# A change to a kernel

A Trainium2 kernel in raw Bass. Each change is traced through the code before it is run; then its result is given, and at the end why.

## The inputs

From the reference program:

~~~python
D_MODEL = 1024
BATCH = 1
SEQ = 1024
DEPTH = 2
N_ATTN_HEADS = 4
QK_NOPE_DIM = 128
QK_ROPE_DIM = 64
QK_HEAD_DIM = QK_NOPE_DIM + QK_ROPE_DIM
V_HEAD_DIM = 128
Q_RANK = 256
KV_RANK = 128
ATTN_WIDTH = N_ATTN_HEADS * V_HEAD_DIM
ROPE_THETA = 10000.0
Q_BLOCK = 128
CONV_CH = 512
CONV_WIDTH = 31
CONV_PAD = CONV_WIDTH // 2
D_MIX = ATTN_WIDTH + CONV_CH
IN_WIDTH = Q_RANK + KV_RANK + QK_ROPE_DIM + 2 * CONV_CH
N_EXPERTS = 16
CAPACITY_FACTOR = 2
EXPERT_FF = 1024
N_MOD = 6
EPS = 1e-6
DEPTH_2 = 1
HEAD_DIM = 64
D_A = D_MODEL // 4
D_B = 3 * D_MODEL // 8
D_C = 3 * D_MODEL // 8
D_MIX_2 = D_A + D_B + D_C
N_HEADS_A = D_A // HEAD_DIM
N_BLOCKS_B = D_B // HEAD_DIM
N_HEADS_C = D_C // HEAD_DIM
CHUNK = 128
CONV_B = 4
LRU_C = 8.0
LORA_W = 64
LORA_A = 64
LORA_G = 128
D_FF = 2816
CONV_FF = 3
LN_EPS = 1e-5
GN_EPS = 64e-5
P_A = 2 * D_A
P_B = 2 * D_B
P_C = 3 * D_C + LORA_W + LORA_A + LORA_G
P_IN = P_A + P_B + P_C
_first_inputs = second_inputs
_drawn_inputs = setup_inputs
def setup_inputs(seed=0):
    out = dict(first_inputs(seed))
    for name, value in second_inputs(seed + 1).items():
        if name != "x":
            out[name + "_2"] = value
    return out
def setup_inputs(seed=0):
    import zlib
    import numpy as np
    out = dict(_drawn_inputs(seed))
    spreads = {}
    factors = {'q_latent_g': 8.0,
     'q_head_g': 8.0,
     'k_head_g': 7.7,
     'conv_b': 3.987,
     'conv_norm_b': 7.432,
     'rwkv_k_k_2': 5.958,
     'rwkv_ln_w_2': 2.809,
     'rwkv_ln_b_2': 2.916}
    for name, (base, spread) in spreads.items():
        noise = np.random.default_rng([zlib.crc32(name.encode()), seed]).standard_normal(out[name].shape)
        drawn = base * np.exp(spread * noise) if base else spread * noise
        out[name] = __import__('jax').numpy.asarray(drawn.astype(out[name].dtype))
    for name, factor in factors.items():
        out[name] = (out[name] * factor).astype(out[name].dtype)
    return out
~~~

## The kernel

This version passes the check below. Parts that the changes do not touch are left out, as marked.

~~~python
import math
from contextlib import ExitStack, contextmanager
import numpy as np
import concourse.bass as bass
from concourse import mybir
F32 = mybir.dt.float32
BF16 = mybir.dt.bfloat16
I32 = mybir.dt.int32
U32 = mybir.dt.uint32
ALU = mybir.AluOpType
ACT = mybir.ActivationFunctionType
AX_X = mybir.AxisListType.X
P = 128
S = 1024
D = 1024
KD = D // P
HALF = 512
NH = S // HALF
# ... lines 19 to 21 left out
HEADS, NOPE, ROPE, VD = 4, 128, 64, 128
# ... lines 23 to 25 left out
PAD = TAPS // 2
KC = CONV_CH // P
IN1 = Q_RANK + KV_RANK + ROPE + 2 * CONV_CH
QT = S // P
N_EXP, FF = 16, 1024
CAP = 2 * S // N_EXP
TOP8 = CAP // 8
ROPE_THETA = 10000.0
HD = 64
# ... lines 35 to 45 left out
def columns(fields):
    at, n = {}, 0
    for name, k in fields:
        at[name] = n
# ... lines 50 to 94 left out
def stage(nc, *names):
    with ExitStack() as held:
        sems = [held.enter_context(nc.semaphore(n)) for n in names]
        yield sems
        nc.clear_and_free_semaphores(sems)
        nc.all_engine_barrier()
class Core:
    def __init__(self, nc, ctx):
        def sb(name, shape, dt=F32):
            return ctx.enter_context(nc.sbuf_tensor(name, shape, dt, allow_name_mangling=True))
# ... lines 105 to 117 left out
        self.ps = ctx.enter_context(nc.psum_tensor("ps", [P, 8, HALF], F32))
    def c(self, name, n=1, rows=P):
        return self.con[0:rows, CON[name]:CON[name] + n]
# ... lines 121 to 126 left out
class Modulation:
    GATES = (2, 5)
    def __init__(self, core, b, which, w, bias, b_row, rows, slots, accs, sems):
        self.core, self.nc, self.b, self.which = core, core.nc, b, which
        self.w, self.bias, self.b_row, self.rows, self.slots, self.accs = w, bias, b_row, rows, slots, accs
        self.landed = sems[:len(slots)]
        self.added, self.summed, self.kept, self.bias_loaded = sems[len(slots):len(slots) + 4]
# ... lines 134 to 164 left out
        nc, core, acc = self.nc, self.core, self.accs[i % len(self.accs)]
        pe.wait_ge(self.added, KD * (i + 1))
        if self.rows[i] in self.GATES:
# ... lines 168 to 175 left out
        nc, core, v = self.nc, self.core, self.rows[i]
# ... lines 177 to 184 left out
def begin(core, a, mod, load_entry):
# ... lines 186 to 258 left out
def scale_row(core, dve, x, t, dest, rooted, inverted, normed):
# ... lines 260 to 263 left out
    nc.vector.tensor_scalar(dest, x[:, t, :], core.squares[:, t:t + 1], None, ALU.mult).then_inc(normed, 1)
def turn_half(core, pe, half, n_rows, banks, normed, kept_act, kept_dve, turned):
    nc = core.nc
    pe.wait_ge(normed, 4 * half + 4)
    for k in range(KD):
        n = KD * half + k
        if n >= len(banks):
            had = n - len(banks)
            pe.wait_ge(kept_dve if had % 2 else kept_act, had // 2 + 1)
# ... lines 273 to 284 left out
def keep_half_dve(core, dve, half, banks, shift_at, turned, kept_dve):
    nc = core.nc
    for k in range(1, KD, 2):
        n = KD * half + k
        dve.wait_ge(turned, n + 1)
        nc.vector.tensor_scalar(core.h[:, k, half * HALF:(half + 1) * HALF], core.ps[:, banks[n % len(banks)], :],
                                core.gain[:, k:k + 1], core.mod[:, shift_at + k:shift_at + k + 1],
                                ALU.mult, ALU.add).then_inc(kept_dve, 1)
LAT = Q_RANK + KV_RANK + ROPE
N_UNITS = HEADS * QT
A_SIZE, B_SIZE, C_SIZE = 11776, 8192, 9472
class Arenas:
    def __init__(self, nc, ctx):
        def sb(name, shape):
            return ctx.enter_context(nc.sbuf_tensor(name, shape, F32, allow_name_mangling=True))
        self.a, self.b, self.c = sb("arena_a", [P, A_SIZE]), sb("arena_b", [P, B_SIZE]), sb("arena_c", [P, C_SIZE])
        self.y = sb("y", [P, KC + 1, S + 2 * PAD])
# ... lines 302 to 304 left out
    def conv(self, j):
        return self.y[:, j, 0:S]
def carve(arena):
    at = [0]
    def take(*shape):
        n = math.prod(shape)
        out = arena[:, at[0]:at[0] + n]
        at[0] += n
        if len(shape) == 2:
# ... lines 314 to 323 stand in the diff
        sp.dma_start(ar.x[:, t, :], x_in[t * P:(t + 1) * P, :]).then_inc(landed[t], 16)
    def conv(j, sem):
        for at in (LAT + CONV_CH + j * P, LAT + j * P):
            sp.dma_start(ar.w_in[:, :, at:at + P], w_k[:, :, at:at + P]).then_inc(sem, 16)
# ... lines 328 to 338 stand in the diff
    conv(3, c3)
    sp.dma_start(wq, a["w_uq"][l].rearrange("(k p) n -> p k n", p=P)).then_inc(att, 16)
    sp.dma_start(wkv, a["w_ukv"][l]).then_inc(att, 16)
    sp.dma_start(core.rope_gains[:], a["rope_gains"][l].partition_broadcast(P)).then_inc(att, 16)
def mix_one(core, ar, a, l, x_in, entry, w_out_landed, mod, loaded_before):
    nc = core.nc
    scale = 1.0 / math.sqrt(QKD)
    x_landed, (w_c0, w_c1, w_lat, w_c2, w_c3, w_att) = entry[:QT], entry[QT:]
    w_conv = [w_c0, w_c1, w_c2, w_c3]
    banks = (4, 5, 6, 7)
    take = carve(ar.c)
    cqT, ckvT = take(2, S), take(S)
    wq, wkv = take(2, HEADS, QKD), take(HEADS, NOPE + VD)
    lat = take(2, Q_RANK + KV_RANK)
    kr, krr, m1, m2 = (take(QT, ROPE) for _ in range(4))
    cosg, sing = (take(QT, 2, ROPE // 2) for _ in range(2))
    junk = ar.c[:, 0:D]
# ... lines 356 to 362 stand in the diff
    take = carve(ar.a)
    probs, probsT = take(2, S), take(2, QT, HALF)
    take = carve(ar.b)
    kT, v = take(HEADS, S), take(QT, HEADS * VD)
    x, y, ps, h = ar.x, ar.y, core.ps, core.h
    hr = ROPE // 2
    n_taps = TAPS * KC
    ring = (4, 5, 0, 1, 2, 3)
    V_, K_, R_, Q_ = range(4)
    with ExitStack() as held, stage(
            nc, "gained", "squared", "rooted", "inverted", "normed", "turned", "kept_act", "kept_dve", "produced",
# ... lines 374 to 398 stand in the diff
                    for n in range(mod.n_pieces):
                        mod.load(sp, n)
                sp.wait_ge(made, 4 * QT)
                sp.wait_ge(q_mult, 2 * QT)
                sp.wait_ge(k_scaled, 2 * QT)
                w_k = a["w_out"][l].rearrange("(k p) n -> p k n", p=P)
                for i, sem in enumerate(w_out_landed):
                    sp.dma_start(ar.w_out[:, 2 * i:2 * i + 2, :], w_k[:, 2 * i:2 * i + 2, :]).then_inc(sem, 16)
            @block.tensor
            def _(pe):
                def conv(j, halves, gate_bank, value_bank):
                    for bank, col in ((gate_bank, LAT + CONV_CH + j * P), (value_bank, LAT + j * P)):
                        for i in halves:
                            for k in range(KD):
                                last = nc.tensor.matmul(ps[:, bank + i, :], ar.w_in[:, k, col:col + P],
                                                        h[:, k, i * HALF:(i + 1) * HALF], start=(k == 0), stop=(k == KD - 1))
                        if halves[-1] == 1:
                            last.then_inc(produced, 1)
                def latents(t):
                    if t >= 2:
                        pe.wait_ge(lat_scaled, 3 * (t - 1))
                    for k in range(KD):
                        last = nc.tensor.matmul(ps[:, t % 2, 0:LAT], h[:, k, t * P:(t + 1) * P], ar.w_in[:, k, 0:LAT],
# ... lines 422 to 450 left out
                conv(2, (0, 1), 4, 6)
# ... lines 452 to 454 left out
                conv(3, (0, 1), 0, 2)
# ... lines 456 to 464 left out
                def free(n):
                    t, i = divmod(n - len(ring), 4)
                    if n < len(ring):
                        if n == 2:
                            pe.wait_ge(gated, 4)
                    elif i == V_:
                        pe.wait_ge(v_kept, t + 1)
                    elif i == K_:
                        pe.wait_ge(k_kept, t + 1)
                    elif i == R_:
# ... lines 475 to 485 stand in the diff
                    else:
                        for k in range(2):
                            if i == R_:
                                last = nc.tensor.matmul(out[:, 0:HEADS * ROPE], cqT[:, k, cols], wq[:, k, :, NOPE:],
                                                        start=(k == 0), stop=(k == 1))
# ... lines 491 to 537 stand in the diff
                    pe.wait_ge(probs_scaled, u + 1)
                    if u:
                        pe.wait_ge(turned_kept, 2 * u)
                    for k in range(QT):
                        last = nc.tensor.transpose(ps[:, 4 + k // 4, (k % 4) * P:(k % 4 + 1) * P],
                                                   probs[:, u % 2, k * P:(k + 1) * P], core.c("ident", P))
# ... lines 544 to 551 left out
                    for k in (2 * i, 2 * i + 1):
                        last = nc.tensor.matmul(ps[:, 6 + b % 2, :], v[:, k, m * VD:(m + 1) * VD], probsT[:, b % 2, k, :],
                                                start=(k == 0), stop=(k == QT - 1))
                    if i == 3:
                        last.then_inc(out_ready, 1)
                pe.wait_ge(v_kept, QT)
# ... lines 558 to 563 stand in the diff
                        scores(u + 1)
                    if u >= 4:
                        weigh(u // 4 - 1, u % 4)
                    turn(u)
                for i in range(4):
                    weigh(N_UNITS // 4 - 1, i)
            @block.scalar
            def _(act):
                for half in range(NH):
# ... lines 573 to 600 left out
                def keep_latents(t):
                    act.wait_ge(lat_turned, t + 1)
                    b = 2 + t % 2
                    for k, (dest, g) in enumerate(((cqT[:, 0], core.p1("q_latent_g", 0)), (cqT[:, 1], core.p1("q_latent_g", 1)),
                                                   (ckvT, core.p1("kv_latent_g")))):
                        nc.scalar.activation(dest[:, t * P:(t + 1) * P], ps[:, b, k * P:(k + 1) * P], ACT.Copy,
# ... lines 607 to 610 left out
                    square_latents(t)
                    if t:
                        keep_latents(t - 1)
                keep_latents(QT - 1)
                sigmoid(2)
# ... lines 616 to 660 stand in the diff
                def exponentials(u):
                    m, t = divmod(u, QT)
                    act.wait_ge(shift_ready, u + 1)
                    if u >= 2:
                        act.wait_ge(probs_turned, 2 * (u - 1))
                    b = 2 * (u % 2)
                    nc.scalar.activation(probs[:, u % 2, :], flat(ps[:, b:b + 2, :]), ACT.Exp, bias=shift[:, u:u + 1],
                                         scale=q_inv[:, t, m:m + 1], accum_out=total[:, u:u + 1]).then_inc(probs_ready, 1)
                def keep_turned(u):
# ... lines 670 to 672 left out
                    for i in range(2):
                        act.wait_ge(probs_turned, 2 * u + i + 1)
                        nc.scalar.activation(probsT[:, b % 2, 4 * i:4 * i + 4, t * P:(t + 1) * P],
                                             ps[:, 4 + i, :].rearrange("p (k n) -> p k n", k=4), ACT.Copy).then_inc(turned_kept, 1)
                def keep_out(b):
                    m, half = divmod(b, 2)
                    act.wait_ge(out_ready, b + 1)
                    nc.scalar.activation(h[:, m, half * HALF:(half + 1) * HALF], ps[:, 6 + b % 2, :], ACT.Copy).then_inc(out_kept, 1)
# ... lines 681 to 689 left out
            def _(dve):
                done, pieces = [0], [0]
                def tap():
                    j, t = divmod(done[0], TAPS)
                    acc, src = ar.conv(j), y[:, j + 1, t:t + S]
# ... lines 695 to 716 left out
                def gate(j):
# ... lines 718 to 720 left out
                    dest = y[:, j + 1, PAD:PAD + S]
                    nc.vector.tensor_tensor(dest, dest, flat(ps[:, b:b + 2, :]), ALU.mult).then_inc(gated, 1)
# ... lines 723 to 747 left out
                for part in range(2):
                    g = core.rope_gains[:, part * hr:(part + 1) * hr].unsqueeze(1).to_broadcast([P, QT, hr])
                    nc.vector.tensor_tensor(cosg[:, :, part, :], core.cos[:], g, ALU.mult).then_inc(tabled, 1)
                    nc.vector.tensor_tensor(sing[:, :, part, :], core.sin[:], g, ALU.mult).then_inc(tabled, 1)
# ... lines 752 to 759 left out
                nc.vector.tensor_tensor(kr[:], kr[:], core.rope_gains[:, ROPE:].unsqueeze(1).to_broadcast([P, QT, ROPE]),
                                        ALU.mult).then_inc(kr_part, 1)
                dve.wait_ge(kr_part, 2)
                for part in range(2):
                    cols = slice(part * hr, (part + 1) * hr)
                    nc.vector.tensor_tensor(m1[:, :, cols], kr[:, :, cols], core.cos[:], ALU.mult).then_inc(kr_part, 1)
                    nc.vector.tensor_tensor(m2[:, :, cols], kr[:, :, cols], core.sin[:], ALU.mult).then_inc(kr_part, 1)
                dve.wait_ge(kr_part, 6)
                nc.vector.tensor_tensor(krr[:, :, 0:hr], m1[:, :, 0:hr], m2[:, :, hr:], ALU.subtract).then_inc(kr_ready, 1)
                nc.vector.tensor_tensor(krr[:, :, hr:], m1[:, :, hr:], m2[:, :, 0:hr], ALU.add).then_inc(kr_ready, 1)
# ... lines 770 to 774 left out
                gate(3)
                if mod is not None:
                    mod.keep(dve, 0, 4)
                    mod.keep(dve, 1, 6)
                    mod.keep(dve, 2, 0)
# ... lines 780 to 831 stand in the diff
                nc.vector.tensor_scalar(q_inv[:], q_inv[:], scale, None, ALU.mult).then_inc(scales, 1)
                dve.wait_ge(scales, 3)
                for u in range(N_UNITS):
                    m, t = divmod(u, QT)
                    b = 2 * (u % 2)
                    dve.wait_ge(scores_ready, u + 1)
                    nc.vector.tensor_reduce(peak[:, u:u + 1], flat(ps[:, b:b + 2, :]), AX_X, ALU.max).then_inc(peak_found, 1)
                    dve.wait_ge(peak_found, u + 1)
                    nc.vector.scalar_tensor_tensor(shift[:, u:u + 1], peak[:, u:u + 1], -1.0, q_inv[:, t, m:m + 1],
                                                   ALU.mult, ALU.mult).then_inc(shift_ready, 1)
# ... lines 842 to 851 left out
def out_projection_one(core, ar, a, l, w_landed, x_in, x_rows, n_rows_out):
# ... lines 853 to 858 left out
    ps, h, ws = core.ps, core.h, ar.w_out
    logits = ps[:, 7, 0:QT * N_EXP].rearrange("p (t e) -> p t e", t=QT)
    take = carve(ar.a)
# ... lines 862 to 864 left out
    with ExitStack() as held, stage(nc, "r_loaded", "grouped", "weighed", "added", "gained", "squared", "rooted", "inverted", "normed",
# ... lines 866 to 872 left out
        def bank_of(what, n):
            return 6 + order.index((what, n)) % 2
        with nc.Block() as block:
            @block.sync
            def _(sp):
                sp.dma_start(x, x_in.rearrange("(t p) d -> p t d", p=P)).then_inc(x_loaded, 16)
# ... lines 879 to 886 left out
            def _(pe):
                def free(what, n):
                    i = order.index((what, n)) - 2
                    if i >= 0:
                        had, m = order[i]
                        if had == "f":
                            pe.wait_ge(ch_normed, m + 1)
                        else:
                            pe.wait_ge(ch_kept, m + 1)
# ... lines 896 to 909 left out
                def project(t, k):
                    src = h[:, k, :] if k < HEADS else ar.conv(k - HEADS)
# ... lines 912 to 985 left out
            def _(dve):
                def describe(t):
                    dve.wait_ge(ch_turned, t + 1)
                    nc.vector.bn_stats(stats[:, t, :], ps[:, bank_of("f", t), :]).then_inc(ch_stats, 1)
                    dve.wait_ge(ch_stats, t + 1)
                    nc.vector.bn_aggr(mv[:, t, :], stats[:, t, :]).then_inc(ch_aggr, 1)
                def normalise(t):
# ... lines 993 to 995 left out
                    nc.vector.tensor_scalar(ln[:, t, :], ps[:, bank_of("f", t), :], mv[:, t, 0:1], mv[:, t, 1:2],
                                            ALU.subtract, ALU.mult).then_inc(ch_normed, 1)
# ... lines 998 to 1024 left out
PIECES = 3 * PER
KPP = KD // PER
# ... lines 1027 to 1029 left out
def route(core, ring, landed, mats, idx, gate):
    nc = core.nc
    rows = 2 * N_EXP
    with ExitStack() as held, stage(
# ... lines 1034 to 1037 left out
        def sb(name, shape, dt=F32):
            return held.enter_context(nc.sbuf_tensor(name, shape, dt, allow_name_mangling=True))
# ... lines 1040 to 1046 left out
        at = sb("at", [rows, CAP], U32)
        lists = sb("lists", [P, 2, rows])
        first = sb("first", [P, N_EXP])
        gap = sb("gap", [P, N_EXP])
        ps = core.ps
# ... lines 1052 to 1054 left out
        with nc.Block() as block:
# ... lines 1056 to 1069 left out
                    last = nc.tensor.transpose(listsT[:, a, :], top[:, a, :], core.c("ident", rows, rows))
# ... lines 1071 to 1078 left out
            def _(dve):
                nc.vector.tensor_reduce(peak[:], logits, AX_X, ALU.max).then_inc(peak_found, 1)
                dve.wait_ge(peak_found, 1)
# ... lines 1082 to 1088 left out
                for a in range(2):
                    part = slice(4 * a, 4 * a + 4)
# ... lines 1091 to 1096 left out
                for r in range(TOP8):
                    src = affT[:] if r == 0 else left[:, (r - 1) % 2, :]
# ... lines 1099 to 1119 left out
def experts(core, ring, landed, mats, idx, gate, n_rows, x_rows, shift_at, mod, next_one):
# ... lines 1121 to 1138 left out
    with ExitStack() as held, stage(
# ... lines 1140 to 1146 left out
        ps = core.ps
        with nc.Block() as block:
# ... lines 1149 to 1188 left out
            def _(pe):
# ... lines 1190 to 1199 left out
                def product(e, m, lhs, bank):
                    for k in range(KD):
                        c = m * per + k // kp
                        if k % kp == 0:
                            pe.wait_ge(landed[c], 16 * (e + 1))
                        for i in range(2):
                            last = nc.tensor.matmul(ps[:, bank + i, :], lhs[:, k * P:(k + 1) * P],
                                                    ring[:, c, k % kp, i * HALF:(i + 1) * HALF],
                                                    start=(k == 0), stop=(k == KD - 1))
                        if k % kp == kp - 1:
                            last.then_inc(w_used, 1)
# ... lines 1211 to 1307 left out
QUARTER = S // 4
LEVELS = 5
DECAY = math.exp(-0.5)
class ArenaTwo:
    def __init__(self, core, ctx):
        nc = core.nc
        z = ctx.enter_context(nc.sbuf_tensor("arena_two", [P, 18432 + 4096 + 4096 + 3072 + 2048 + 4096 + 1216], F32))
        at = [0]
        def take(n):
            at[0] += n
            return z[:, at[0] - n:at[0]]
# ... lines 1319 to 1370 left out
def mix_two(core, z, a, x_in, w_out_landed):
    nc = core.nc
    h, ps = core.h, core.ps
# ... lines 1374 to 1398 left out
    with ExitStack() as held, stage(nc, *names) as sems, stage(nc, *chunk_names) as chunk_sems:
# ... lines 1400 to 1412 left out
        def pair_free(key):
            what, n = key
# ... lines 1415 to 1429 left out
        def bank_free(key):
            what, n = key[0], key[1]
# ... lines 1432 to 1451 left out
        def both(x):
# ... lines 1453 to 1461 left out
        with nc.Block() as block:
            @block.tensor
            def _(pe):
# ... lines 1465 to 1490 left out
                def decay_and_rate(q):
                    if q == 0:
                        pe.wait_ge(acted, 1)
                    for part, what in enumerate(("w", "a")):
                        rows = slice(part * HD, (part + 1) * HD)
# ... lines 1496 to 1610 left out
                        last = nc.tensor.transpose(out[:, q, :], src[:, q, :], core.c("ident", P))
# ... lines 1612 to 1656 left out
                def fill(i):
# ... lines 1658 to 1679 left out
                    qr, part = divmod(i - 6, 4)
# ... lines 1681 to 1727 left out
            def _(sp):
                w_k = a["w_in_2"].rearrange("(k p) n -> p k n", p=P)
                def rows(t):
                    sp.dma_start(z.x[:, t, :], x_in[t * P:(t + 1) * P, :]).then_inc(x_landed[t], 16)
# ... lines 1732 to 1803 left out
                            nc.gpsimd.tensor_tensor(mat[new % 2], all_q(core.c("ident", P)), mat[new % 2], ALU.subtract).then_inc(init, 1)
# ... lines 1805 to 1815 left out
            def _(act):
# ... lines 1817 to 1916 left out
                def fill(i):
# ... lines 1918 to 1925 left out
                    qr, part = divmod(i - 6, 4)
# ... lines 1927 to 1958 left out
            def _(dve):
# ... lines 1960 to 2019 left out
                def shift(i):
                    x, src, at = shifts[i], flat(pair(("shift", i))), mu_of[i]
# ... lines 2022 to 2114 left out
                def scale_out(qr):
                    cols = slice(qr * QUARTER, (qr + 1) * QUARTER)
# ... lines 2117 to 2124 left out
                def gate_out(qr):
                    cols = slice(qr * QUARTER, (qr + 1) * QUARTER)
# ... lines 2127 to 2154 left out
                def fill(i):
# ... lines 2156 to 2168 left out
                    qr, part = divmod(i - 6, 4)
# ... lines 2170 to 2176 left out
                def between(i, q):
                    qr, part = divmod(i - 6, 4)
# ... lines 2179 to 2210 left out
def out_projection_two(core, z, a, w_landed, x_in, x_rows):
# ... lines 2212 to 2217 left out
    with stage(nc, "grouped", "weighed", "added", "gained", "squared", "rooted", "inverted", "normed", "turned", "kept_act", "kept_dve",
               "x_loaded", "stored") as \
            (grouped, weighed, added, gained, squared, rooted, inverted, normed, turned, kept_act, kept_dve, x_loaded, stored):
        with nc.Block() as block:
            @block.sync
            def _(sp):
# ... lines 2224 to 2226 left out
                sp.dma_start(x, x_in.rearrange("(t p) d -> p t d", p=P)).then_inc(x_loaded, 16)
# ... lines 2228 to 2282 left out
def ffn_up(core, w, hid):
    nc = core.nc
    edge = CONV_FF - 1
    with ExitStack() as held, stage(nc, "w0", "w1", "edges", "product_ready", "gate_kept", "tapped", "silu_ready", "hid_made") as \
            (w0, w1, edges, product_ready, gate_kept, tapped, silu_ready, hid_made):
        def sb(name, shape):
            return held.enter_context(nc.sbuf_tensor(name, shape, F32, allow_name_mangling=True))
# ... lines 2290 to 2292 left out
        ps = core.ps
        landed = [w0, w1]
        w_k = w.rearrange("(k p) (a n) -> p k a n", p=P, a=2)
        with nc.Block() as block:
# ... lines 2297 to 2328 left out
            def _(act):
                def tile(j, i, b, first=False):
# ... lines 2331 to 2333 left out
                    nc.scalar.activation(g[:, edge:], flat(ps[:, 4 * b:4 * b + 2, :]), ACT.Copy).then_inc(gate_kept, 1)
# ... lines 2335 to 2357 left out
def ffn_down(core, w, hid, x_in, final_row, out):
    nc = core.nc
    groups = KF // 2
    with ExitStack() as held, stage(nc, *[f"w{i}" for i in range(groups)], "x_loaded", "row_loaded", "w_used", "grouped", "weighed", "added",
                                    "squared", "rooted", "inverted", "normed", "stored") as sems:
        landed = sems[:groups]
        x_loaded, row_loaded, w_used, grouped, weighed, added, squared, rooted, inverted, normed, stored = sems[groups:]
# ... lines 2365 to 2370 left out
        with nc.Block() as block:
            @block.sync
            def _(sp):
                sp.dma_start(x[:], x_in.rearrange("(t p) d -> p t d", p=P)).then_inc(x_loaded, 16)
                for half in range(NH):
                    for g in range(groups):
                        if half:
                            sp.wait_ge(w_used, g + 1)
                        sp.dma_start(ws[:, 2 * g:2 * g + 2, :],
                                     w_k[:, 2 * g:2 * g + 2, half * HALF:(half + 1) * HALF]).then_inc(landed[g], 16)
# ... lines 2381 to 2412 left out
            def _(dve):
# ... lines 2414 to 2421 left out
                for n in range(NH * QT):
                    half, t = divmod(n, QT)
                    cols = slice(half * HALF, (half + 1) * HALF)
# ... lines 2425 to 2430 left out
                    nc.vector.tensor_tensor(step[:, n % 2, :], core.ps[:, t, :], core.gate2[:, cols], ALU.mult).then_inc(weighed, 1)
                    dve.wait_ge(weighed, n + 1)
                    nc.vector.tensor_tensor(x[:, t, cols], x[:, t, cols], step[:, n % 2, :], ALU.add).then_inc(added, 1)
# ... lines 2434 to 2436 left out
def program(nc, a, out):
    n_rows = nc.dram_tensor("n_rows", (S, D), F32, kind="Internal").ap()
    x_rows = nc.dram_tensor("x_rows", (S, D), F32, kind="Internal").ap()
    with ExitStack() as ctx:
        core = Core(nc, ctx)
# ... lines 2442 to 2446 left out
def modulation_of(core, a, b, rows, slots, accs, sems):
    if b < DEPTH:
        return Modulation(core, b, 0, a["w_ada"][b], lambda v: core.p1("b_ada", v * KD, P, KD), a["b_ada_row"][b], rows, slots, accs, sems)
    return Modulation(core, b, 1, a["w_mod_2"], lambda v: core.p2("b_mod", v * KD, KD), a["b_mod_row"], rows, slots, accs, sems)
def block_one(core, a, l, x_in, n_rows, x_rows):
    nc = core.nc
    with ExitStack() as held:
        ar = Arenas(nc, held)
        entry = held.enter_context(stage(nc, *ENTRY))
        w_out_landed = held.enter_context(stage(nc, "wa", "wb", "wc", "wd"))
        mod = None
# ... lines 2458 to 2464 stand in the diff
        out_projection_one(core, ar, a, l, w_out_landed, x_in, x_rows, n_rows)
    mats = [a["w_gate"][l], a["w_up"][l], a["w_down"][l]]
    with ExitStack() as held:
        ring = held.enter_context(nc.sbuf_tensor("w_ring", [P, PIECES, KPP, FF], F32, allow_name_mangling=True))
        idx = held.enter_context(nc.sbuf_tensor("idx", [P, N_EXP], U32, allow_name_mangling=True))
# ... lines 2470 to 2472 left out
        sems = held.enter_context(stage(nc, *Modulation.names(4)))
        mod = modulation_of(core, a, l + 1, tuple(range(N_MOD)), [side[:, i, :] for i in range(4)], [side[:, 4 + i, :] for i in range(2)], sems)
# ... lines 2475 to 2477 left out
        route(core, ring, landed, mats, idx, gate)
        experts(core, ring, landed, mats, idx, gate, n_rows, x_rows, 3 * KD, mod, next_one)
def block_two(core, a, x_in, out):
    nc = core.nc
    with ExitStack() as held:
        z = ArenaTwo(core, held)
        w_landed = held.enter_context(stage(nc, "wa", "wb"))
        mix_two(core, z, a, x_in, w_landed)
        out_projection_two(core, z, a, w_landed, x_in, x_in)
    with nc.sbuf_tensor("ffn_hidden", [P, KF, S], F32) as hid:
        ffn_up(core, a["ffn_w_up_2"], hid)
        ffn_down(core, a["ffn_w_down_2"], hid, x_in, a["norm_final"], out)
# ... lines 2490 to 2492 left out
def lay_out(v):
    def cols(x):
# ... lines 2495 to 2521 left out
    for name in TWO:
        if name not in two:
            src = other.get(name)
            if src is None:
                src = v[name + "_2"] if name + "_2" in v else v["rwkv_" + name + "_2"]
# ... lines 2527 to 2545 left out
~~~

## The check

Each version is built for the chip and then run in the instruction-level simulator with its race detector on. The run must end, and the outputs must be finite and agree with the reference within bounds. A version can fail by a data race, a semaphore race, a deadlock, NaN or inf, wrong values, a read of memory that it has not written, or a refusal by the build. The simulator fills memory that was never written with NaN and refuses most reads of bytes that still belong to an earlier tile.

## Change 1, to the kernel above

~~~diff
--- before.py
+++ after.py
@@ -314,10 +314,19 @@
             return out.rearrange("p (a b) -> p a b", a=shape[0])
         if len(shape) == 3:
             return out.rearrange("p (a b c) -> p a b c", a=shape[0], b=shape[1])
+        if len(shape) == 4:
+            return out.rearrange("p (a b c d) -> p a b c d", a=shape[0], b=shape[1], c=shape[2])
         return out
     return take
+PREP = [t + i * QT // 2 for t in range(QT // 2) for i in range(2)]
+Q_TURN, ROPE_TURN, K_TURN, KR_TURN = range(4)
+TURNS = [(n, kind) for n in range(QT) for kind in ((Q_TURN, ROPE_TURN, K_TURN, KR_TURN) if n % 2 else (Q_TURN, ROPE_TURN, K_TURN))]
+def turn_bank(n, kind):
+    return 6 + TURNS.index((n, kind)) % 2
+def turns_to(n, kind):
+    return TURNS.index((n, kind)) + 1
 ENTRY = [f"x{t}" for t in range(QT)] + ["w_c0", "w_c1", "w_lat", "w_c2", "w_c3", "w_att"]
-def load_entry(sp, core, ar, a, l, x_in, sems):
+def load_entry(sp, core, ar, a, l, x_in, sems, first):
     landed, (c0, c1, lat, c2, c3, att) = sems[:QT], sems[QT:]
     w_k = a["w_in"][l].rearrange("(k p) n -> p k n", p=P)
     def rows(t):
@@ -328,11 +337,13 @@
     take = carve(ar.c)
     take(2, S), take(S)
     wq, wkv = take(2, HEADS * QKD), take(HEADS * (NOPE + VD))
-    for t in range(4):
-        rows(t)
-    conv(0, c0)
-    for t in range(4, QT):
-        rows(t)
+    if first:
+        for t in range(4):
+            rows(t)
+        conv(0, c0)
+        for t in range(4, QT):
+            rows(t)
+        return
     conv(1, c1)
     sp.dma_start(ar.w_in[:, :, 0:LAT], w_k[:, :, 0:LAT]).then_inc(lat, 16)
     conv(2, c2)
@@ -356,7 +367,7 @@
     spare = m1.rearrange("p a n -> p (a n)")
     take = carve(ar.a)
     tok_q, tok_k = take(3, HEADS * NOPE), take(3, HEADS * NOPE)
-    tok_r = take(3, 2 * HEADS * ROPE)
+    tok_qr, tok_kr = take(3, HEADS, NH, ROPE), take(2, HEADS, NH, ROPE)
     sq_k, sq_q = take(2, HEADS, NOPE), take(2, HEADS, QKD)
     qm = take(2, 2, HEADS * ROPE)
     raw_r = take(2, HEADS * ROPE)
@@ -374,25 +385,27 @@
             "sigmoided", "edged", "gated", "tapped", "lat_made", "lat_squared", "lat_rooted", "lat_inverted", "lat_scaled", "lat_turned",
             "latT_kept", "tabled", "kr_part", "kr_ready", "made", "v_kept", "k_squared", "k_kept", "r_squared", "r_kept", "q_squared",
             "q_kept", "k_summed", "q_summed", "k_rooted", "k_inverted", "k_scaled", "q_mult", "q_turned_rope",
-            "head_turned", "qT_kept", "ropeT_kept", "kT_kept", "scales", "scores_ready", "peak_found", "shift_ready",
+            "head_turned", "qT_kept", "ropeT_kept", "kT_kept", "krT_kept", "scales", "scores_ready", "peak_found", "shift_ready",
             "probs_ready", "total_inverted", "probs_scaled", "probs_turned", "turned_kept", "out_ready", "out_kept") as sems:
         (gained, squared, rooted, inverted, normed, turned, kept_act, kept_dve, produced,
          sigmoided, edged, gated, tapped, lat_made, lat_squared, lat_rooted, lat_inverted, lat_scaled, lat_turned,
          latT_kept, tabled, kr_part, kr_ready, made, v_kept, k_squared, k_kept, r_squared, r_kept, q_squared,
          q_kept, k_summed, q_summed, k_rooted, k_inverted, k_scaled, q_mult, q_turned_rope,
-         head_turned, qT_kept, ropeT_kept, kT_kept, scales, scores_ready, peak_found, shift_ready,
+         head_turned, qT_kept, ropeT_kept, kT_kept, krT_kept, scales, scores_ready, peak_found, shift_ready,
          probs_ready, total_inverted, probs_scaled, probs_turned, turned_kept, out_ready, out_kept) = sems
         def sb(name, shape):
             return held.enter_context(nc.sbuf_tensor(name, shape, F32, allow_name_mangling=True))
         lat_sum, lat_inv = sb("lat_sum", [P, QT, 3]), sb("lat_inv", [P, QT, 2])
         kr_bias, gqk = sb("kr_bias", [P, QT]), sb("gqk", [P, 1])
         k_inv, q_inv = sb("k_inv", [P, QT, HEADS]), sb("q_inv", [P, QT, HEADS])
+        krT = sb("k_rope", [P, HEADS, HALF])
         peak, shift, total, inv = (sb(n, [P, N_UNITS]) for n in ("peak", "shift", "total", "inv"))
         with nc.Block() as block:
             @block.sync
             def _(sp):
                 if not loaded_before:
-                    load_entry(sp, core, ar, a, l, x_in, entry)
+                    load_entry(sp, core, ar, a, l, x_in, entry, True)
+                load_entry(sp, core, ar, a, l, x_in, entry, False)
                 if mod is not None:
                     mod.load_bias(sp)
                     sp.wait_ge(turned, 2 * KD)
@@ -475,11 +488,10 @@
                         pe.wait_ge(r_kept, t + 1)
                     else:
                         pe.wait_ge(q_kept, t + 1)
-                def product(t, i):
-                    n = 4 * t + i
-                    free(n)
-                    cols = slice(t * P, (t + 1) * P)
-                    out = ps[:, ring[n % len(ring)], :]
+                def product(n, i):
+                    free(4 * n + i)
+                    cols = slice(PREP[n] * P, (PREP[n] + 1) * P)
+                    out = ps[:, ring[(4 * n + i) % len(ring)], :]
                     if i in (V_, K_):
                         last = nc.tensor.matmul(out, ckvT[:, cols], wkv[:, :, NOPE:] if i == V_ else wkv[:, :, 0:NOPE],
                                                 start=True, stop=True)
@@ -491,47 +503,57 @@
                             else:
                                 last = nc.tensor.matmul(out, cqT[:, k, cols], wq[:, k, :, 0:NOPE], start=(k == 0), stop=(k == 1))
                     last.then_inc(made, 1)
-                def turn_heads(t, i):
-                    n, c = 3 * t + i, t % 3
-                    had = n - 2
-                    if had >= 0:
-                        pe.wait_ge((qT_kept, ropeT_kept, kT_kept)[had % 3], had // 3 + 1)
-                    if i == 0:
-                        pe.wait_ge(q_kept, t + 1)
-                        src = tok_q[:, c, :]
-                    elif i == 1:
-                        pe.wait_ge(q_turned_rope, 2 * (t + 1))
-                        pe.wait_ge(k_scaled, 2 * (t + 1))
-                        src = tok_r[:, c, :]
+                def turn_heads(n, kind):
+                    at = TURNS.index((n, kind)) - 2
+                    if at >= 0:
+                        had, what = TURNS[at]
+                        if what == Q_TURN:
+                            pe.wait_ge(qT_kept, had + 1)
+                        elif what == ROPE_TURN:
+                            pe.wait_ge(ropeT_kept, had + 1)
+                        elif what == K_TURN:
+                            pe.wait_ge(kT_kept, had + 1)
+                        else:
+                            pe.wait_ge(krT_kept, had // 2 + 1)
+                    if kind == Q_TURN:
+                        pe.wait_ge(q_kept, n + 1)
+                        src = tok_q[:, n % 3, :]
+                    elif kind == ROPE_TURN:
+                        pe.wait_ge(q_turned_rope, 2 * (n + 1))
+                        src = tok_qr[:, n % 3].rearrange("p m i n -> p (m i n)")
                     else:
-                        src = tok_k[:, c, :]
+                        pe.wait_ge(k_scaled, 2 * (n + 1))
+                        src = tok_k[:, n % 3, :] if kind == K_TURN else tok_kr[:, n // 2 % 2].rearrange("p m i n -> p (m i n)")
                     for m in range(4):
-                        last = nc.tensor.transpose(ps[:, 6 + n % 2, m * P:(m + 1) * P], src[:, m * P:(m + 1) * P], core.c("ident", P))
+                        last = nc.tensor.transpose(ps[:, turn_bank(n, kind), m * P:(m + 1) * P], src[:, m * P:(m + 1) * P],
+                                                   core.c("ident", P))
                     last.then_inc(head_turned, 1)
-                for t in range(QT + 2):
-                    if t < QT:
-                        product(t, V_)
-                        product(t, K_)
-                    if t >= 2:
-                        turn_heads(t - 2, 0)
-                    if t < QT:
-                        product(t, R_)
-                    if t >= 2:
-                        turn_heads(t - 2, 1)
-                    if t < QT:
-                        product(t, Q_)
-                    if t >= 2:
-                        turn_heads(t - 2, 2)
+                for n in range(QT + 2):
+                    if n < QT:
+                        product(n, V_)
+                        product(n, K_)
+                    if n >= 2:
+                        turn_heads(n - 2, Q_TURN)
+                    if n < QT:
+                        product(n, R_)
+                    if n >= 2:
+                        turn_heads(n - 2, ROPE_TURN)
+                    if n < QT:
+                        product(n, Q_)
+                    if n >= 2:
+                        turn_heads(n - 2, K_TURN)
+                        if n % 2:
+                            turn_heads(n - 2, KR_TURN)
                 def scores(u):
                     m, t = divmod(u, QT)
                     if u >= 2:
                         pe.wait_ge(probs_ready, u - 1)
-                    rows = slice((m % 2) * ROPE, (m % 2 + 1) * ROPE)
                     for i in range(NH):
-                        cols = slice(i * HALF, (i + 1) * HALF)
-                        out = ps[:, 2 * (u % 2) + i, :]
-                        nc.tensor.matmul(out, h[:, m, t * P:(t + 1) * P], kT[:, m, cols], start=True, stop=False)
-                        last = nc.tensor.matmul(out, h[rows, 4 + m // 2, t * P:(t + 1) * P], h[rows, 6 + m // 2, cols],
+                        nc.tensor.matmul(ps[:, 2 * (u % 2) + i, :], h[:, m, t * P:(t + 1) * P], kT[:, m, i * HALF:(i + 1) * HALF],
+                                         start=True, stop=False)
+                    for i in range(NH):
+                        rows = slice(i * ROPE, (i + 1) * ROPE)
+                        last = nc.tensor.matmul(ps[:, 2 * (u % 2) + i, :], h[rows, 4 + m, t * P:(t + 1) * P], krT[rows, m, :],
                                                 start=False, stop=True)
                     last.then_inc(scores_ready, 1)
                 def turn(u):
@@ -558,6 +580,7 @@
                 pe.wait_ge(qT_kept, QT)
                 pe.wait_ge(ropeT_kept, QT)
                 pe.wait_ge(kT_kept, QT)
+                pe.wait_ge(krT_kept, QT // 2)
                 scores(0)
                 for u in range(N_UNITS):
                     if u + 1 < N_UNITS:
@@ -616,45 +639,47 @@
                 sigmoid(3)
                 def bank_of(t, i):
                     return ring[(4 * t + i) % len(ring)]
-                for t in range(QT + 2):
-                    c, b = t % 3, t % 2
-                    if t < QT:
-                        act.wait_ge(made, 4 * t + 1)
-                        nc.scalar.activation(v[:, t, :], ps[:, bank_of(t, V_), :], ACT.Copy).then_inc(v_kept, 1)
-                    if t >= 2:
-                        act.wait_ge(head_turned, 3 * (t - 2) + 1)
-                        nc.scalar.activation(h[:, 0:HEADS, (t - 2) * P:(t - 1) * P],
-                                             ps[:, 6 + (3 * (t - 2)) % 2, :].rearrange("p (m n) -> p m n", m=HEADS),
+                for n in range(QT + 2):
+                    c, b = n % 3, n % 2
+                    if n < QT:
+                        t = PREP[n]
+                        act.wait_ge(made, 4 * n + 1)
+                        nc.scalar.activation(v[:, t, :], ps[:, bank_of(n, V_), :], ACT.Copy).then_inc(v_kept, 1)
+                    if n >= 2:
+                        had = PREP[n - 2]
+                        act.wait_ge(head_turned, turns_to(n - 2, Q_TURN))
+                        nc.scalar.activation(h[:, 0:HEADS, had * P:(had + 1) * P],
+                                             ps[:, turn_bank(n - 2, Q_TURN), :].rearrange("p (m n) -> p m n", m=HEADS),
                                              ACT.Copy).then_inc(qT_kept, 1)
-                    if t < QT:
-                        act.wait_ge(made, 4 * t + 2)
-                        src = ps[:, bank_of(t, K_), :]
-                        if t >= 2:
-                            act.wait_ge(k_summed, t - 1)
-                            act.wait_ge(q_summed, t - 1)
+                    if n < QT:
+                        act.wait_ge(made, 4 * n + 2)
+                        src = ps[:, bank_of(n, K_), :]
+                        if n >= 2:
+                            act.wait_ge(k_summed, n - 1)
+                            act.wait_ge(q_summed, n - 1)
                         nc.scalar.activation(sq_k[:, b].rearrange("p m n -> p (m n)"), src, ACT.Square).then_inc(k_squared, 1)
-                        if t >= 3:
-                            act.wait_ge(head_turned, 3 * (t - 2))
+                        if n >= 3:
+                            act.wait_ge(head_turned, turns_to(n - 3, K_TURN))
                         nc.scalar.activation(tok_k[:, c, :], src, ACT.Copy).then_inc(k_kept, 1)
-                        act.wait_ge(made, 4 * t + 3)
+                        act.wait_ge(made, 4 * n + 3)
                         nc.scalar.activation(sq_q[:, b, :, NOPE:],
-                                             ps[:, bank_of(t, R_), 0:HEADS * ROPE].rearrange("p (m n) -> p m n", m=HEADS),
+                                             ps[:, bank_of(n, R_), 0:HEADS * ROPE].rearrange("p (m n) -> p m n", m=HEADS),
                                              ACT.Square).then_inc(r_squared, 1)
-                        if t >= 2:
-                            act.wait_ge(q_mult, 2 * (t - 1))
-                        nc.scalar.activation(raw_r[:, b, :], ps[:, bank_of(t, R_), 0:HEADS * ROPE], ACT.Copy).then_inc(r_kept, 1)
-                        act.wait_ge(made, 4 * t + 4)
-                        src = ps[:, bank_of(t, Q_), :]
+                        if n >= 2:
+                            act.wait_ge(q_mult, 2 * (n - 1))
+                        nc.scalar.activation(raw_r[:, b, :], ps[:, bank_of(n, R_), 0:HEADS * ROPE], ACT.Copy).then_inc(r_kept, 1)
+                        act.wait_ge(made, 4 * n + 4)
+                        src = ps[:, bank_of(n, Q_), :]
                         nc.scalar.activation(sq_q[:, b, :, 0:NOPE], src.rearrange("p (m n) -> p m n", m=HEADS),
                                              ACT.Square).then_inc(q_squared, 1)
                         nc.scalar.activation(tok_q[:, c, :], src, ACT.Copy).then_inc(q_kept, 1)
-                        act.wait_ge(k_summed, t + 1)
+                        act.wait_ge(k_summed, n + 1)
                         nc.scalar.activation(k_inv[:, t, :], k_inv[:, t, :], ACT.Sqrt, bias=kr_bias[:, t:t + 1],
                                              scale=1.0 / QKD).then_inc(k_rooted, 1)
-                    if t >= 2:
-                        act.wait_ge(head_turned, 3 * (t - 2) + 3)
-                        nc.scalar.activation(kT[:, 0:HEADS, (t - 2) * P:(t - 1) * P],
-                                             ps[:, 6 + (3 * (t - 2) + 2) % 2, :].rearrange("p (m n) -> p m n", m=HEADS),
+                    if n >= 2:
+                        act.wait_ge(head_turned, turns_to(n - 2, K_TURN))
+                        nc.scalar.activation(kT[:, 0:HEADS, had * P:(had + 1) * P],
+                                             ps[:, turn_bank(n - 2, K_TURN), :].rearrange("p (m n) -> p m n", m=HEADS),
                                              ACT.Copy, scale=gqk[:]).then_inc(kT_kept, 1)
                 act.wait_ge(q_summed, QT)
                 nc.scalar.activation(q_inv[:], q_inv[:], ACT.Sqrt, bias=core.c("eps"), scale=1.0 / QKD).then_inc(scales, 1)
@@ -780,52 +805,62 @@
                     mod.keep(dve, 3, 1)
                 dve.wait_ge(tabled, 5)
                 dve.wait_ge(kr_ready, 2)
-                def sum_k(t):
-                    dve.wait_ge(k_squared, t + 1)
-                    nc.vector.tensor_reduce(k_inv[:, t, :], sq_k[:, t % 2], AX_X, ALU.add).then_inc(k_summed, 1)
-                def turn_q_rope(t):
-                    b, c = t % 2, t % 3
+                def sum_k(n):
+                    dve.wait_ge(k_squared, n + 1)
+                    nc.vector.tensor_reduce(k_inv[:, PREP[n], :], sq_k[:, n % 2], AX_X, ALU.add).then_inc(k_summed, 1)
+                def turn_q_rope(n):
+                    b, c = n % 2, n % 3
                     src = raw_r[:, b, :].rearrange("p (m n) -> p m n", m=HEADS)
                     part = [qm[:, b, i, :].rearrange("p (m n) -> p m n", m=HEADS) for i in range(2)]
-                    dest = tok_r[:, c, 0:HEADS * ROPE].rearrange("p (m n) -> p m n", m=HEADS)
-                    dve.wait_ge(r_kept, t + 1)
+                    dve.wait_ge(r_kept, n + 1)
                     for i, table in enumerate((cosg, sing)):
-                        g = table[:, t].rearrange("p a n -> p (a n)").unsqueeze(1).to_broadcast([P, HEADS, ROPE])
+                        g = table[:, PREP[n]].rearrange("p a n -> p (a n)").unsqueeze(1).to_broadcast([P, HEADS, ROPE])
                         nc.vector.tensor_tensor(part[i], src, g, ALU.mult).then_inc(q_mult, 1)
-                    dve.wait_ge(q_mult, 2 * (t + 1))
-                    if t >= 3:
-                        dve.wait_ge(head_turned, 3 * (t - 3) + 2)
-                    nc.vector.tensor_tensor(dest[:, :, 0:hr], part[0][:, :, 0:hr], part[1][:, :, hr:], ALU.subtract).then_inc(q_turned_rope, 1)
-                    nc.vector.tensor_tensor(dest[:, :, hr:], part[0][:, :, hr:], part[1][:, :, 0:hr], ALU.add).then_inc(q_turned_rope, 1)
-                def keep_rope(t):
-                    dve.wait_ge(head_turned, 3 * t + 2)
+                    dve.wait_ge(q_mult, 2 * (n + 1))
+                    if n >= 3:
+                        dve.wait_ge(head_turned, turns_to(n - 3, ROPE_TURN))
+                    both = [P, HEADS, NH, hr]
+                    low = [part[i][:, :, 0:hr].unsqueeze(2).to_broadcast(both) for i in range(2)]
+                    high = [part[i][:, :, hr:].unsqueeze(2).to_broadcast(both) for i in range(2)]
+                    nc.vector.tensor_tensor(tok_qr[:, c, :, :, 0:hr], low[0], high[1], ALU.subtract).then_inc(q_turned_rope, 1)
+                    nc.vector.tensor_tensor(tok_qr[:, c, :, :, hr:], high[0], low[1], ALU.add).then_inc(q_turned_rope, 1)
+                def keep_rope(n):
+                    t = PREP[n]
+                    dve.wait_ge(head_turned, turns_to(n, ROPE_TURN))
                     nc.vector.tensor_copy(h[:, 4:8, t * P:(t + 1) * P],
-                                          ps[:, 6 + (3 * t + 1) % 2, :].rearrange("p (m n) -> p m n", m=4)).then_inc(ropeT_kept, 1)
-                def scale_k(t):
-                    c = t % 3
-                    dve.wait_ge(k_rooted, t + 1)
+                                          ps[:, turn_bank(n, ROPE_TURN), :].rearrange("p (m n) -> p m n", m=4)).then_inc(ropeT_kept, 1)
+                def keep_k_rope(j):
+                    dve.wait_ge(head_turned, turns_to(2 * j + 1, KR_TURN))
+                    nc.vector.tensor_copy(krT[:, :, j * P:(j + 1) * P],
+                                          ps[:, turn_bank(2 * j + 1, KR_TURN), :].rearrange("p (m n) -> p m n", m=4)).then_inc(krT_kept, 1)
+                def scale_k(n):
+                    c, t, j = n % 3, PREP[n], n // 2
+                    dve.wait_ge(k_rooted, n + 1)
                     nc.vector.reciprocal(k_inv[:, t, :], k_inv[:, t, :]).then_inc(k_inverted, 1)
-                    dve.wait_ge(k_inverted, t + 1)
-                    dve.wait_ge(k_kept, t + 1)
+                    dve.wait_ge(k_inverted, n + 1)
+                    dve.wait_ge(k_kept, n + 1)
                     each = tok_k[:, c, :].rearrange("p (m n) -> p m n", m=HEADS)
                     by = k_inv[:, t, :].unsqueeze(2)
                     nc.vector.tensor_tensor(each, each, by.to_broadcast([P, HEADS, NOPE]), ALU.mult).then_inc(k_scaled, 1)
-                    nc.vector.tensor_tensor(tok_r[:, c, HEADS * ROPE:].rearrange("p (m n) -> p m n", m=HEADS),
-                                            krr[:, t, :].unsqueeze(1).to_broadcast([P, HEADS, ROPE]),
+                    if j >= 2 and n % 2 == 0:
+                        dve.wait_ge(head_turned, turns_to(2 * j - 3, KR_TURN))
+                    nc.vector.tensor_tensor(tok_kr[:, j % 2, :, n % 2, :], krr[:, t, :].unsqueeze(1).to_broadcast([P, HEADS, ROPE]),
                                             by.to_broadcast([P, HEADS, ROPE]), ALU.mult).then_inc(k_scaled, 1)
-                def sum_q(t):
-                    dve.wait_ge(q_squared, t + 1)
-                    dve.wait_ge(r_squared, t + 1)
-                    nc.vector.tensor_reduce(q_inv[:, t, :], sq_q[:, t % 2], AX_X, ALU.add).then_inc(q_summed, 1)
-                for t in range(QT + 2):
-                    if t < QT:
-                        sum_k(t)
-                        turn_q_rope(t)
-                    if t >= 2:
-                        keep_rope(t - 2)
-                    if t < QT:
-                        scale_k(t)
-                        sum_q(t)
+                def sum_q(n):
+                    dve.wait_ge(q_squared, n + 1)
+                    dve.wait_ge(r_squared, n + 1)
+                    nc.vector.tensor_reduce(q_inv[:, PREP[n], :], sq_q[:, n % 2], AX_X, ALU.add).then_inc(q_summed, 1)
+                for n in range(QT + 2):
+                    if n < QT:
+                        sum_k(n)
+                        turn_q_rope(n)
+                    if n >= 2:
+                        keep_rope(n - 2)
+                    if n < QT:
+                        scale_k(n)
+                        sum_q(n)
+                    if n >= 3 and n % 2:
+                        keep_k_rope(n // 2 - 1)
                 dve.wait_ge(scales, 1)
                 nc.vector.reciprocal(q_inv[:], q_inv[:]).then_inc(scales, 1)
                 dve.wait_ge(scales, 2)
@@ -2458,7 +2493,7 @@
         if l == 0:
             with stage(nc, *Modulation.names(6)) as sems:
                 first = modulation_of(core, a, 0, (0, 1), [core.h[:, i, :] for i in range(6)], [core.h[:, 6 + i, :] for i in range(2)], sems)
-                begin(core, a, first, lambda sp: load_entry(sp, core, ar, a, 0, x_in, entry))
+                begin(core, a, first, lambda sp: load_entry(sp, core, ar, a, 0, x_in, entry, True))
             sems = held.enter_context(stage(nc, *Modulation.names(4)))
             mod = modulation_of(core, a, 0, (2, 5, 3, 4), [ar.x[:, i, :] for i in range(4)], [ar.x[:, 4 + i, :] for i in range(4)], sems)
         mix_one(core, ar, a, l, x_in, entry, w_out_landed, mod, l == 0)
~~~

### Trace

1. Hunks in diff order.
 - `carve` gains a four-dimension view. `PREP`, `TURNS`, `turn_bank` and `turns_to` are new.
 - `load_entry` gains `first`: the true call loads x and w_c0 and returns; the false call loads w_c1, w_lat, w_c2, w_c3 and w_att.
 - Arena a: `tok_r` becomes `tok_qr` [3,4,2,64] and `tok_kr` [2,4,2,64].
 - A semaphore `krT_kept` and an SBUF tensor `krT` [P,4,512] are added. The sync block makes both load calls.
 - PE: products are indexed by position n, `turn_heads` by (n, kind), banks 6 and 7 by `turn_bank`. `scores` takes rope keys from `krT`, with a different matmul order.
 - ACT and DVE: loops run over n with tile `PREP[n]`. Rope query is written twice; `keep_k_rope` is added.
 - `block_one` passes `True` to the load in `begin`.

2. Load split. For l = 0, `begin` gets the true call and `mix_one` the false one. For l = 1, `if not loaded_before:` makes the true call and the false one follows. Each semaphore therefore gets its DMAs once: 32 on each conv semaphore, 16 on lat, 48 on att. Could the later loads land on bytes in use? `wq` and `wkv` sit at 3072 to 5632 of arena c; `junk` is 0 to 1024, `lat` starts at 5632. The w_in columns are distinct. The moved loads precede `sp.wait_ge(turned, 2 * KD)` in the sync stream, so that wait cannot hold them back. Their consumers use the same entry semaphores. No second printed caller keeps the old signature.

3. Sizes. Arena a holds 1536+1536+1536+1024+1024+1536+1024+512 = 9728 floats, below 11776. The later overlay of `probs` and `probsT` covers 0 to 10240. `krT` adds 8192 bytes. The block-one arenas with `y` take 117760+21080 = 138840; the small tensors take 964, giving 147996 with `krT`, plus little padding. `ArenaTwo` alone takes 37056*4 = 148224 over the same `Core`. Room therefore exists, since that block is already built.

4. Tile order. `i * QT // 2` is 0 or 4, so `PREP` = 0,4,1,5,2,6,3,7. For n = 2j+i the tile is j+4i. `tok_kr[:, j % 2, :, n % 2, :]` puts tile j in i = 0 and tile j+4 in i = 1. Flattened as (m i n), head m's 128 columns transpose to partitions i*64+n. `krT[:, :, j * P:(j + 1) * P]` thus holds key half i on partitions 64i to 64i+63, columns j*128 onward. `scores` reads `krT[rows, m, :]` with `rows` at 64i for half i. The query copy in `h[rows, 4 + m, ...]` is the same for both i, because the query is written through both `NH` entries. Values agree.

5. Rope arithmetic. `low[0] - high[1]` and `high[0] + low[1]` match the old expressions. The output [P,4,2,32] and inputs with steps 64,0,1 have three free dimensions; the Trainium skill's DVE scalar-operand page says the tensor-tensor layout carries three 3-D patterns. Both inputs are SBUF at partition 0. All 128 columns per head are written before the turn waits `q_turned_rope` at 2(n+1). Legal and initialised.

6. Turn numbering. `TURNS` begins 0:(0,Q), 1:(0,R), 2:(0,K), 3:(1,Q), 4:(1,R), 5:(1,K), 6:(1,KR), 7:(2,Q), 8:(2,R), 9:(2,K), 10:(3,Q), and totals 28. PE issues Q, ROPE, K, then KR when n is odd; n and n-2 share parity, so the order matches and `turns_to` counts correctly. Does each bank have its previous reader awaited? Index 7 waits index 5 through `kT_kept` 2; index 8 waits index 6 through `krT_kept` 1; index 10 waits index 8 through `ropeT_kept` 3. Each wait names the evacuation of that bank.

7. Can these waits form a cycle?
 - n = 3: KR(1) at index 6 waits index 4, `ropeT_kept` 2. DVE does `keep_rope(1)` after `turn_q_rope(3)`, which needs `r_kept` 4, hence product R(3). PE issued R(3) before ROPE_TURN(1) and KR(1).
 - n = 4: (2,R) waits `krT_kept` 1, from the end of DVE trip 3. That needs `q_squared` 4 from product Q(3) and `head_turned` 7 from KR(1), both in PE trip 3. ACT trip 3 needs `turns_to(0, K_TURN)` = 3, done in PE trip 2.
 - n = 5: KR(3), index 13, waits `ropeT_kept` 4 from DVE trip 5, needing R(5), already issued; ACT's `tok_k` there needs count 10, reached in PE trip 4.
 - n = 9: index 27 waits index 25, `ropeT_kept` 8; DVE does `keep_rope(7)` before `keep_k_rope(3)`. `krT_kept` reaches 4 on trips 3, 5, 7, 9.
 No cycle.

8. Slot reuse. `tok_kr` slot 0 is rewritten at n = 4 after `turns_to(1, KR_TURN)` = 7, which PE meets in trip 3; slot 1 at n = 6 waits KR(3), from PE trip 5. The odd half follows on the same DVE stream. `tok_qr` waits ROPE of n-3, `tok_k` K of n-3, and `tok_q` is written after that same ACT wait. `sq_k`, `sq_q` and `raw_r` keep their two-deep waits with n in place of t. `k_inv` rows are written, rooted and inverted at the same `PREP[n]`, and `kr_bias` uses the same t. On ACT, `had` is set under n >= 2, where both its uses lie.

9. Scores. Bank 2(u%2) receives a full matmul with `start=True`; bank 2(u%2)+1 likewise; then rows 0-63 add into the first and rows 64-127 into the second. Do the two row tiles collide? The PSUM page forbids different row tiles in one bank together; these are different banks. Between a full matmul and the partial one for the same bank, they share row groups. Each bank holds one open group, so `first_mm` clears nothing of the other. The TensorE page states matmuls complete in program order, so the increment on `last` covers all four. `probs_ready` still guards bank reuse.

10. Transition to attention. `scores(0)` waits all of `qT_kept`, `ropeT_kept`, `kT_kept` and now `pe.wait_ge(krT_kept, QT // 2)`. The writes of `probs` follow `shift_ready`, hence those waits, so every tok buffer in arena a has been consumed. Banks 6 and 7 pass to `weigh` only later. `w_out` loading waits `k_scaled` 16, the last read of `krr`.

11. Weighing: no fault followed through to a failure. The riskiest new access is the `krT` read by half-row matmuls; `krT_kept` at 4 orders it, and the separate banks keep the two row tiles apart. Residual risk lies in left-out lines and unusual access patterns. The forecast is a pass.

Verdict before the run: it passes the check (chance of passing: 88 in 100).

### Result

The version passed the check. It also gave the right result on a Trainium2 chip.

## Why change 1 passed

A near version deadlocked:

~~~text
DeadlockException: Deadlock detected!
simulate(): machine quiescent with 14 timeline(s) still parked — deadlock:
  Core 0: PE waits for DVE, DVE waits for PE.
  The program has branches, so an instruction said to be still to come may never run.
  Core 0: PE is stuck at I-811 (EventSemaphore, just before kernel.py:528): krT_kept (Sem168) is 0 and must be >= 1. DVE I-2507 (TensorCopy, kernel.py:834) would add 1, but comes 1 instruction after I-2505, where DVE is stuck; 3 more instructions would add to it.
  Core 0:
~~~

From that version to this one:

~~~diff
--- before.py
+++ after.py
@@ -857,10 +857,9 @@
                     if n >= 2:
                         keep_rope(n - 2)
-                    if n >= 4 and n % 2 == 0:
-                        keep_k_rope(n // 2 - 2)
                     if n < QT:
                         scale_k(n)
                         sum_q(n)
-                keep_k_rope(QT // 2 - 1)
+                    if n >= 3 and n % 2:
+                        keep_k_rope(n // 2 - 1)
                 dve.wait_ge(scales, 1)
                 nc.vector.reciprocal(q_inv[:], q_inv[:]).then_inc(scales, 1)
~~~

The easiest place to break is the two-bank ring of transposes. Index 8, (2, `ROPE_TURN`), reuses the bank of index 6, (1, `KR_TURN`), so PE runs `pe.wait_ge(krT_kept, had // 2 + 1)`, at least 1, before it. DVE's `keep_rope(2)` waits `turns_to(2, ROPE_TURN)` = 9, the increment of that same turn. `keep_k_rope(0)` must therefore stand before `keep_rope(2)` on DVE.

Here `if n >= 3 and n % 2:` puts `keep_k_rope(n // 2 - 1)` at the end of trip 3, ahead of trip 4. Its own needs are met in PE trip 3: KR(1) is `head_turned` 7, and it waits `ropeT_kept` 2 from `keep_rope(1)`, earlier in DVE trip 3.

The near version ran `keep_k_rope(n // 2 - 2)` in trip 4, after `keep_rope(n - 2)`. Its message shows `krT_kept` at 0 where PE needs 1, and DVE's I-2507, the copy that would add it, behind I-2505 where DVE is stuck. I-2505 is not named; it is likely `keep_rope(2)`. The rule comes from the code: a queue stuck at a wait cannot reach the later instruction that would release its partner. The message confirms the pair of engines.

The trace in hindsight. The forecast was right. Step 7 decided it: its n = 4 item says `krT_kept` 1 comes "from the end of DVE trip 3" and traces that back to Q(3) and KR(1) in PE trip 3. Step 6 supplied the bank pair, index 8 after index 6. The recount gives 28 turns, 9728 floats of arena a and 147996 bytes, as written.

Step 11 ranked the `krT` read in `scores` as riskiest, whereas the near run broke in the ordering of step 7. Step 2 rests partly on left-out call sites and step 3 on left-out allocations; the pass settles both. The chip result was right as well, so the half-row matmuls of step 9 gave correct scores there.

To carry over. When a new kind of transpose joins a two-bank ring, list for each turn the evacuation it waits on, and check that the evacuating engine issues that copy before any wait on the turn it releases.
